# A change to a kernel

A Trainium2 kernel in raw Bass. Each change is traced through the code before it is run; then its result is given, and at the end why.

## The inputs

From the reference program:

~~~python
D_MODEL = 1024
BATCH = 1
SEQ = 1024
DEPTH = 1
DEC_BATCH = 8
DEC_SEQ = 4
PAST_LEN = 4096
PAGE_SIZE = 128
N_HEADS = 8
HEAD_DIM = 64
ATT_WIDTH = N_HEADS * HEAD_DIM
Q_BLOCK = 128
CONV_CH = D_MODEL // 2
CONV_WIDTH = 31
PEER_HEADS = 8
N_KEYS = 128
N_EXPERTS = N_KEYS * N_KEYS
PEER_KEY_DIM = 256
HALF_KEY = PEER_KEY_DIM // 2
TOPK = 16
PEER_BLOCK = 128
PLE_DIM = 256
RMS_EPS = 1e-6
LN_EPS = 1e-5
IN_SPLITS = (ATT_WIDTH, 2 * ATT_WIDTH, 3 * ATT_WIDTH, 3 * ATT_WIDTH + N_HEADS,
             3 * ATT_WIDTH + N_HEADS + CONV_CH, 3 * ATT_WIDTH + N_HEADS + 2 * CONV_CH,
             3 * ATT_WIDTH + N_HEADS + 2 * CONV_CH + D_MODEL)
IN_COLS = 3 * ATT_WIDTH + N_HEADS + 2 * CONV_CH + 2 * D_MODEL
kernel_name = 'fox_conformer_peer_hybrid_step'
F32 = jnp.float32
~~~

The reference program's inputs, by name, type and shape:

~~~text
x_prompt: float32 [1, 1024, 1024]
x_sample: float32 [8, 4, 1024]
cache_k: float32 [1, 320, 128, 8, 64]
cache_v: float32 [1, 320, 128, 8, 64]
cache_lf: float32 [1, 320, 128, 8]
state_conv: float32 [1, 8, 30, 512]
page_table: int32 [8, 32]
p_prompt: float32 [1, 1, 1024, 256]
p_sample: float32 [1, 8, 4, 256]
g_mix: float32 [1, 1024]
w_in: float32 [1, 1024, 4616]
b_f: float32 [1, 8]
w_dw: float32 [1, 31, 512]
b_dw: float32 [1, 512]
ln_g: float32 [1, 512]
ln_b: float32 [1, 512]
w_conv_proj: float32 [1, 512, 1024]
w_att_proj: float32 [1, 512, 1024]
w_out: float32 [1, 1024, 1024]
g_ffn: float32 [1, 1024]
w_pq: float32 [1, 1024, 2048]
sub_keys: float32 [1, 2, 128, 128]
exp_u: float32 [1, 16384, 1024]
exp_v: float32 [1, 16384, 1024]
g_ple: float32 [1, 1024]
w_ple: float32 [1, 256, 1024]
w_ple_gate: float32 [1, 1024, 1024]
g_final: float32 [1024]
~~~

## The kernel

This version passes the check below. Parts that the changes do not touch are left out, as marked.

~~~python
import numpy as np
import concourse.bass as bass
from concourse import mybir
from contextlib import ExitStack
F32 = mybir.dt.float32
F32R = mybir.dt.float32r
I32 = mybir.dt.int32
U32 = mybir.dt.uint32
ACT = mybir.ActivationFunctionType
ALU = mybir.AluOpType
AX = mybir.AxisListType
ds = bass.ds
P = 128
# ... lines 14 to 16 left out
NT = SEQ // P
BD, SD = 8, 4
NS = BD * SD
T = SEQ + NS
NCH = 3
CW = T // NCH
H, DH = 8, 64
AW = H * DH
AC = AW // P
HPC = P // DH
CC = 512
CK = CC // P
# ... lines 29 to 31 left out
NPAGES = 32
PH, NK, TOPK = 8, 128, 16
SLOTS = PH * TOPK
# ... lines 35 to 41 left out
COL_CB = COL_CA + CC
COL_GA = COL_CB + CC
# ... lines 44 to 48 left out
NTURN = NPAGES // QUAD
# ... lines 50 to 75 left out
class Scope:
# ... lines 77 to 93 left out
    def over(self, name, shape, dt, at):
        return self.nc.alloc_sbuf_tensor_at(f"{self.stage}_{name}", shape, dt, offset=at)
# ... lines 96 to 102 left out
def load_norm(nc, sh, io, uT):
    with Scope(nc, "load") as s:
# ... lines 105 to 107 left out
        vrow, wrow = s.sb("vrow", [NVEC, P]), s.sb("wrow", [CWID * CK, P])
# ... lines 109 to 117 left out
        rows = [P] * NT + [NS]
        @block.sync
        def _(sp):
            for t in range(NT + 1):
                if t == 2:
                    for row, v, n in ((V_MIX, io["g_mix"], KD), (V_PLE, io["g_ple"], KD),
                                      (V_BDW, io["b_dw"], CK), (V_LNG, io["ln_g"], CK), (V_LNB, io["ln_b"], CK)):
# ... lines 125 to 146 left out
        def _(pe):
# ... lines 148 to 150 left out
            n = CWID * CK
# ... lines 152 to 185 left out
        def _(dve):
# ... lines 187 to 192 left out
            for t in range(NT + 1):
# ... lines 194 to 200 left out
                if t == 0:
                    dve.wait_ge(e["vec_turned"], 1)
                    dve.tensor_copy(sh.vec[:, :], vbank[:, 0:NVEC]).then_inc(e["vec_copied"], 1)
                    dve.tensor_copy(sh.wdw[:, :], vbank[:, 64:64 + CWID * CK]).then_inc(e["vec_copied"], 1)
# ... lines 205 to 212 left out
def project_inputs(nc, sh, io, uT, u_at, qkvT, qkvS, z, keep, vtok, gp, gs, pages, at):
    w = w_view(io["w_in"])
    start = [i * P for i in range(3 * AC)]
    for c in range(CK):
        start += [COL_CB + c * P, COL_CA + c * P]
    NQ, N = 3 * AC, len(start)
    HB = BD // 2
    ZAT = 3
    NROW = 9 + NG * SD
    with Scope(nc, "inproj") as s:
        ring = s.over("w", [P, WS, KD, P], F32, at["att"])
        whigh = s.over("w_high", [P, 2, KD, P], F32R, at["y"])
        wlow = s.over("w_low", [P, 2, KD, P], F32R, at["y"] + 8 * KD * P)
        tri = s.over("tri", [P, P], F32, at["att"] + 4 * WS * KD * P)
        lftok = s.over("lftok", [P, NT + 1, H], F32, at["y"] + 16 * KD * P)
        tot, later = (s.over(x, [P, NG, H], F32, at["y"] + 16 * KD * P + 4 * (NT + 1) * H + 4 * i * NG * H)
                      for i, x in enumerate(("totals", "later")))
        past = s.over("past", [BD * PAD // 2, 2, CC], F32, at["v"])
        a = s.over("a", [H, T], F32, at["gp"])
        lfp = s.over("lf_pages", [P, NG, PAGE * H], F32, at["att"])
        run = s.over("running", [P, NG, H, PAGE], F32, at["att"] + 4 * NG * PAGE * H)
        sh.qh = qh = s.over("qh", [DH + 2, 2, SEQ], F32, at["qkv"])
        sh.kh = kh = s.over("kh", [DH + 2, 2, SEQ], F32, at["qkv"] + 8 * SEQ)
# ... lines 236 to 242 stand in the diff
        sg = s.sb("sg", [P, T])
        banks = [[s.ps(f"b{q}{c}") for c in range(NCH)] for q in range(2)]
        pb = [s.ps("p0"), s.ps("p1")]
        lb, decay = pb[1][:, 0:(NT + 1) * H], pb[1][:, 0:NG * H]
        loaded = [s.sem(f"w_loaded{j}") for j in range(WS)]
        names = ("x_high x_split w_high w_split wf_loaded wf_high wf_split ready act_freed dve_freed z_turned z_made past_loaded "
                 "past_turned past_copied runs_made zeroed tok_turned tok_copied first_stored "
                 "k_turned v_turned k_copied v_copied lf_turned lf_copied z_step z_ready exp_ready ln_ready keep_made rows_stored "
                 "pt_loaded tri_step tri_made scan_step summed later_ready excl_ready later_copied sample_copied")
        e = {n: s.sem(n) for n in names.split()}
        block = s.block()
        got = sh.lf_gathered
        def by_act(x):
            return x % 2 == 0
        def freed_before(x):
            mine = [y for y in range(x - 1) if (y - x) % 2 == 0]
            return NCH * len(mine)
        def turned_at(x):
            return [t for t in range(NT + 1) if min(x - NQ, NT) == t or (x == N - 1 and t == NT)]
        @block.sync
        def _(sp):
# ... lines 264 to 267 left out
            def store_keys(t):
                sp.wait_ge(e["k_copied"], t + 1)
                dst = io["k_prompt"][0, 0, t * P:(t + 1) * P].rearrange("p h d -> p (h d)") if t < NT \
                    else io["k_sample"][0].rearrange("b s h d -> (b s) (h d)")
                sp.dma_start(dst, kst[0:P if t < NT else NS, t % 2, :]).then_inc(sh.k_stored[t % 2], 16)
# ... lines 273 to 285 left out
            def store_head_rows():
                sp.wait_ge(e["act_freed"], NCH * AC)
                sp.wait_ge(e["dve_freed"], NCH * AC)
# ... lines 289 to 295 left out
            sp.dma_start(past[:, :, :], io["state_conv"][0].rearrange("(a b) w c -> (b w) a c", a=2)).then_inc(e["past_loaded"], 16)
            sp.dma_start(wf[:, :, :], w[:, :, QKV:QKV + H]).then_inc(e["wf_loaded"], 16)
            sp.dma_start(io["conv_sample"][0, :, 0:PAD - SD], io["state_conv"][0, :, SD:PAD]).then_inc(e["first_stored"], 16)
            for g in range(NG):
                sp.dma_start(pages.row_page[:, g:g + 1], io["page_table"][GRP * g:GRP * g + GRP].rearrange("b (n a) -> (b n) a", a=1))\
                    .then_inc(e["pt_loaded"], 16)
            pages.load_table(sp)
            for x in range(WS, N):
                load(x)
                if x == 9:
                    store_decay_rows()
                if x == 11:
                    sp.wait_ge(e["lf_copied"], 1)
                    sp.dma_start(io["lf_prompt"][0, 0].rearrange("(t p) h -> p t h", p=P), lftok[:, 0:NT, :]).then_inc(e["first_stored"], 16)
                    sp.dma_start(io["lf_sample"][0].rearrange("b s h -> (b s) h"), lftok[0:NS, NT, :]).then_inc(e["first_stored"], 16)
                if x == 13:
                    store_head_rows()
                if x >= 16:
                    store_keys(x - 16)
            sp.wait_ge(e["rows_stored"], 16 * NROW)
            sp.wait_ge(e["sample_copied"], 1)
# ... lines 317 to 323 stand in the diff
            for g in range(NG):
                sp.wait_ge(e["excl_ready"], H * (g + 1))
                sp.dma_start(sh.ex_s[g], run[:, g, :, :]).then_inc(sh.decay_stored, 16)
            sp.wait_ge(e["tok_copied"], 2)
            sp.dma_start(io["conv_sample"][0, :, PAD - SD:PAD], tok[:, :]).then_inc(sh.out_stored, 16)
            sp.dma_start(io["conv_prompt"][0, 0], tokp[:, :]).then_inc(sh.out_stored, 16)
            sp.dma_start(io["v_prompt"][0, 0].rearrange("(t p) h d -> p t (h d)", p=P), vtok[:, 0:NT, :]).then_inc(sh.out_stored, 16)
            sp.wait_ge(e["first_stored"], 48)
        @block.gpsimd
        def _(pool):
            pool.memset(keep[:, :], 1.0).then_inc(e["keep_made"], 1)
            pool.wait_ge(e["keep_made"], 1)
            pool.memset(keep[:, :].rearrange("h (b s) -> h b s", s=SD)[:, :, 0:1], 0.0).then_inc(e["keep_made"], 1)
            st = Steps(pool, e["tri_step"])
            st.link(pool.memset(tri[:, :], 1.0))
            st.link(pool.affine_select(out=tri[:, :], in_=tri[:, :], compare_op=ALU.is_ge, fill=0.0, base=0,
                                       pattern=[[-1, P]], channel_multiplier=1))
            t3 = tri[:, :].rearrange("p (b n) -> p b n", n=NPAGES)
            pool.affine_select(out=t3, in_=t3, compare_op=ALU.is_ge, fill=0.0, base=NPAGES - 1,
                               pattern=[[NPAGES, GRP], [0, NPAGES]], channel_multiplier=-1).then_inc(e["tri_made"], 1)
            for x in range(N):
                pool.wait_ge(loaded[x % WS], 16 * (x // WS) + 16)
                if x >= 2:
                    pool.wait_ge(e["ready"], NCH * (x - 1))
# ... lines 348 to 358 left out
            pool.wait_ge(e["w_split"], N)
            pool.wait_ge(e["pt_loaded"], 16 * NG)
            for g in range(NG):
                pool.indirect_dma_start(lfp[:, g, :], None, io["cache_lf"][0].rearrange("n k h -> n (k h)"),
                                        bass.IndirectOffsetOnAxis(pages.row_page[:, g:g + 1], 0)).then_inc(got[g], 16)
        @block.tensor
        def _(pe):
# ... lines 366 to 371 left out
            def turn_rows(t):
                n = P if t < NT else NS
# ... lines 374 to 379 left out
            for x in range(N):
                for c in range(NCH):
# ... lines 382 to 385 left out
                    if x >= 2:
                        pe.wait_ge(e["act_freed"] if by_act(x) else e["dve_freed"], freed_before(x) - NCH + c + 1)
                    triple(banks[x % 2][c][:, 0:CW], c, whigh[:, x % 2, :, :], wlow[:, x % 2, :, :]).then_inc(e["ready"], 1)
                    if x == N - 1 and c == 0:
# ... lines 390 to 395 left out
                if x == 1:
                    pe.wait_ge(e["past_loaded"], 16)
                    for h in range(2):
                        for c in range(CK):
# ... lines 400 to 402 left out
                if x == ZAT:
                    pe.wait_ge(e["wf_split"], 1)
                    pe.wait_ge(e["past_copied"], 2)
                    for c in range(NCH):
# ... lines 407 to 409 left out
                if x == 7:
                    pe.wait_ge(e["ln_ready"], 1)
                    pe.wait_ge(e["z_made"], NCH)
                    for t in range(NT + 1):
                        n = P if t < NT else NS
                        last = pe.transpose(lb[0:n, t * H:(t + 1) * H], z[:, t * P:t * P + n], sh.ident[0:H, 0:H])
                    last.then_inc(e["lf_turned"], 1)
                if x == NQ:
                    pe.wait_ge(e["lf_copied"], 1)
                    pe.wait_ge(e["act_freed"], NCH * NQ // 2)
                    pe.wait_ge(e["dve_freed"], NCH * NQ // 2)
                if x == N - 1:
# ... lines 422 to 427 left out
            for c in range(CK):
                pe.transpose(pb[0][0:PAD, c * P:(c + 1) * P], gp[:, c, SEQ:SEQ + PAD], sh.ident[:, :])
            for c in range(CK):
                last = pe.transpose(pb[1][0:NS, c * P:(c + 1) * P], runs[:, c * NS:(c + 1) * NS], sh.ident[:, :])
            last.then_inc(e["tok_turned"], 1)
        @block.scalar
        def _(act):
            def take_key_rows(t):
                n = P if t < NT else NS
# ... lines 437 to 439 left out
                if t >= 2:
                    act.wait_ge(sh.k_stored[t % 2], 16 * (t // 2))
                act.activation(kst[0:n, t % 2, :], pb[0][0:n, :], ACT.Copy).then_inc(e["k_copied"], 1)
            for c in range(NCH):
                act.activation(high[:, :, cols(c)], uT[:, :, cols(c)], ACT.Copy).then_inc(e["x_high"], 1)
            for x in range(N):
                if by_act(x):
                    for c in range(NCH):
                        act.wait_ge(e["ready"], NCH * x + c + 1)
# ... lines 449 to 452 left out
                        else:
                            if x > NQ and c == 0:
                                act.wait_ge(e["dve_freed"], NCH * x // 2)
# ... lines 456 to 465 left out
        def _(dve):
            def take_value_rows(t):
                n = P if t < NT else NS
                dve.wait_ge(e["v_turned"], t + 1)
                dve.tensor_copy(vtok[0:n, t, :], pb[1][0:n, :]).then_inc(e["v_copied"], 1)
            for c in range(NCH):
# ... lines 472 to 474 left out
            for h in range(2):
                for c in range(CK):
# ... lines 477 to 479 left out
            for x in range(N):
                if not by_act(x):
                    for c in range(NCH):
                        dve.wait_ge(e["ready"], NCH * x + c + 1)
# ... lines 484 to 492 left out
                        dve.wait_ge(e["act_freed"], NCH * (x // 2) + c + 1)
# ... lines 494 to 499 left out
                if x == ZAT:
                    for c in range(NCH):
# ... lines 502 to 504 left out
                    dve.wait_ge(e["z_made"], NCH)
# ... lines 506 to 524 left out
                if x == 9:
# ... lines 526 to 528 left out
                    dve.tensor_copy(lftok[0:NS, NT, :], lbt[0:NS, NT, :]).then_inc(e["lf_copied"], 1)
                if x == NQ:
                    dve.wait_ge(e["act_freed"], NCH * NQ // 2)
                    dve.wait_ge(e["dve_freed"], NCH * NQ // 2)
# ... lines 533 to 535 left out
                if x == N - 3:
# ... lines 537 to 544 left out
                if x == N - 2:
                    dve.wait_ge(e["later_ready"], NG)
                    dve.tensor_copy(flat(later), decay).then_inc(e["later_copied"], 1)
            dve.wait_ge(e["dve_freed"], NCH * N // 2)
            for c in range(CK):
                last = dve.tensor_copy(runs[:, c * NS:(c + 1) * NS].rearrange("p (b s) -> p b s", s=SD), gs[:, c, :, PAD:PAD + SD])
# ... lines 551 to 558 left out
            dve.tensor_copy(tok[:, :], pb[1][0:NS, :]).then_inc(e["tok_copied"], 1)
PAGES_AT = 191 * 1024
class Pages:
    def __init__(self, nc, s, io):
        self.io = io
        self.table, self.row_page = s.sb("table", [1, 2, BD * NPAGES], I32), s.sb("page_of_row", [P, NG], I32)
        self.ring = s.over("pages", [P, 4, QUAD, AW], F32, PAGES_AT)
        self.table_loaded = s.sem("table_loaded")
        self.page_in = [s.sem(f"pages_loaded{r}") for r in range(4)]
        self.regs = None
    def load_table(self, sp):
        pt = self.io["page_table"]
        sp.dma_start(self.table[:, 0, :], pt.rearrange("(a b) n -> a (b n)", a=1)).then_inc(self.table_loaded, 16)
        for g in range(NG):
            for b in range(GRP):
                at = GRP * NPAGES * g + b
                sp.dma_start(self.table[:, 1, at:at + GRP * (NPAGES - 1) + 1:GRP], pt[GRP * g + b:GRP * g + b + 1, :],
                             allow_slow_non_contiguous=True).then_inc(self.table_loaded, 16)
    def load_quad(self, sp, r, row, at, cache):
        sp.load(self.regs, self.table[0:1, row, at:at + QUAD])
        for p in range(QUAD):
# ... lines 580 to 592 stand in the diff
        first = isinstance(w, int) and w == 0
        for c in channels:
            wc = sh.wdw[:, c:c + 1] if first else sh.wdw[:, ds(w * CK + c, 1)]
            yp = yT[:, c, 0:SEQ]
            ys = yT[:, c, SEQ:T].rearrange("p (b s) -> p b s", s=SD)
            for at, y, x in ((c, yp, gp[:, c, 0:SEQ] if first else gp[:, c, ds(w, SEQ)]),
                             (CK + c, ys, gs[:, c, :, 0:SD] if first else gs[:, c, :, ds(w, SD)])):
                if first:
                    bdw = sh.vec[:, V_BDW + c:V_BDW + c + 1]
                    ins = dve.tensor_scalar(y, x, wc, bdw, ALU.mult, ALU.add)
                else:
                    dve.wait_ge(done[at], w)
                    ins = dve.scalar_tensor_tensor(out=y, in0=x, scalar=wc, in1=y, op0=ALU.mult, op1=ALU.add)
                ins.then_inc(done[at], 1)
    return tap
def attention(nc, sh, io, qkvS, vtok, attT, taps, pages, qkv_at, tok_at):
    L = NPAGES * PAGE
    W4 = QUAD * PAGE
    NI = NPAGES // QUAD
    RK = DH + 2
    NUN = H * NT
# ... lines 614 to 654 left out
    with Scope(nc, "att") as s:
# ... lines 656 to 665 left out
        ring = pages.ring
# ... lines 667 to 684 left out
        page_in = pages.page_in
# ... lines 686 to 699 left out
        def _(sp):
            def load_head(hd):
                b = hd % 2
                if hd >= 2:
                    sp.wait_ge(e["scores_ready"], NT * (hd - 1))
                sp.dma_start(qh[:, b, :], sh.q_s[hd]).then_inc(loaded[b], 16)
                sp.dma_start(kh[:, b, :], sh.k_s[hd]).then_inc(loaded[b], 16)
            def load_step(q):
                g, i, x = split(q)
                r = stage_of(q)
                if q >= 4:
                    g4, x4 = (q - 4) // STEPS, (q - 4) % STEPS
                    if x4 < KSTEPS:
                        sp.wait_ge(x_turned[1], t_at[1][("key", AC * (q - 4) + 3)] + 1)
                    else:
                        sp.wait_ge(e["values_done"], KSTEPS * g4 + x4 - KSTEPS + 1)
                if q % STEPS < KSTEPS:
                    pages.load_quad(sp, r, 0, (GRP * g + x) * NPAGES + QUAD * i, io["cache_k"])
                else:
                    pages.load_quad(sp, r, 1, GRP * NPAGES * g + (QUAD * i + x) * GRP, io["cache_v"])
            def load_vnew(g):
                if g:
# ... lines 722 to 728 stand in the diff
            load_vnew(0)
            for j in range(NSLOT):
                for q in keys_at(j) + values_at(j):
                    if q + 4 < NG * STEPS:
                        load_step(q + 4)
                for hd in range(2, H):
                    if j == NT * (hd - 1) - 1:
                        load_head(hd)
                for g in range(1, NG):
                    if j == base[g]:
                        load_vnew(g)
            sp.wait_ge(sh.out_stored, 48)
        @block.gpsimd
        def _(pool):
            def load_bias(g):
                if g:
                    pool.wait_ge(e["pc_made"], NI * g)
                    pool.wait_ge(e["pn_made"], g)
                for b in range(GRP):
                    for q in range(SD):
                        row = GRP * q + b
                        pool.dma_start(lg[row::GRP * SD, 0:L].rearrange("h (n k) -> h n k", k=PAGE),
                                     sh.ex_s[g, b * NPAGES:(b + 1) * NPAGES].rearrange("n h k -> h n k")).then_inc(sh.bias_loaded, 16)
# ... lines 752 to 990 left out
        def _(dve):
# ... lines 992 to 1083 left out
            for j in range(NSLOT):
# ... lines 1085 to 1101 left out
                if tap < CWID * CK:
                    taps(dve, tap // CK, (tap % CK,))
# ... lines 1104 to 1109 left out
                if tap < CWID * CK:
                    taps(dve, tap // CK, (tap % CK,))
# ... lines 1112 to 1117 left out
class QueryWeights:
    def __init__(self, nc, s, io, at):
        self.io = io
        self.w = s.over("query_w", [P, 3, KD, 2 * P], F32, at)
        self.sk = s.over("sub_keys", [P, 2, P], F32, at + 3 * 8 * KD * P)
# ... lines 1123 to 1126 left out
    def load_first(self, sp):
        sp.dma_start(self.sk[:, :, :], self.io["sub_keys"][0].rearrange("a n d -> n a d")).then_inc(self.sk_loaded, 16)
        for h in range(3):
            self.load(sp, h)
def first_tokens(nc, sh, io, attT, yT, u2A, queries):
# ... lines 1132 to 1134 left out
    with Scope(nc, "first") as s:
        uT, u_at = s.placed("uT", [P, KD, TA])
        u_low = s.over("u_low", [P, KD, TA], F32R, u_at)
# ... lines 1138 to 1145 left out
        sq, rn = s.over("sq", [P, CK, T], F32, wout_at), s.sb("rn", [P, NCH, CW])
# ... lines 1147 to 1151 left out
        g_loaded, p_loaded = ([s.sem(f"{x}_loaded{j}") for j in range(4)] for x in ("gate", "proj"))
# ... lines 1153 to 1159 left out
        def _(sp):
# ... lines 1161 to 1178 left out
            for y in range(4, NG2):
                load_gate(y)
                load_proj(y)
                if y == KD + 3:
                    sp.wait_ge(e["yT_made"], CK)
# ... lines 1184 to 1187 left out
            queries.load_first(sp)
# ... lines 1189 to 1204 left out
        def _(pe):
            def gate(y):
                pe.wait_ge(e["w_split"], y + 1)
                if y >= 2:
                    pe.wait_ge(e["sig_made"], y - 1)
                out = pb[2 * (y % 2)][:, 0:TA]
                for k in range(KD):
                    if y == 0 and k % 4 == 0:
                        pe.wait_ge(e["u_split"], k // 4 + 1)
                    pe.matmul(out, high[:, y % 2, k, :], u_high[:, k, :], start=k == 0, stop=False)
                    pe.matmul(out, low[:, y % 2, k, :], u_high[:, k, :], start=False, stop=False)
                    last = pe.matmul(out, high[:, y % 2, k, :], u_low[:, k, :], start=False, stop=k == KD - 1)
                last.then_inc(e["gate_ready"], 1)
            def means():
                for c in range(NCH):
                    for k in range(CK):
                        last = pe.matmul(mb[c][:, 0:CW], sh.ones[:, :], yT[:, k, cols(c)], start=k == 0, stop=k == CK - 1)
                    last.then_inc(e["mean_ready"], 1)
            def variance(c):
# ... lines 1224 to 1226 left out
                for k in range(CK):
                    last = pe.matmul(vb[c][:, 0:CW], sh.ones[:, :], sq[:, k, cols(c)], start=k == 0, stop=k == CK - 1)
                last.then_inc(e["var_ready"], 1)
            def project(y):
# ... lines 1231 to 1234 left out
                if y == KD:
                    pe.wait_ge(e["yT_made"], CK)
# ... lines 1237 to 1256 left out
            for y in range(NG2):
                gate(y)
                if 1 <= y <= NCH:
# ... lines 1260 to 1269 left out
        def _(act):
# ... lines 1271 to 1283 left out
            def silu(k):
                if k == 0:
                    act.wait_ge(e["scaled"], NCH * CK)
                    act.wait_ge(e["var_ready"], NCH)
                act.activation(sq[:, k, :], yT[:, k, :], ACT.Sigmoid, bias=sh.vec[:, V_LNB + k:V_LNB + k + 1]).then_inc(e["made"], 1)
            for c in range(NCH):
                squares(c)
            for y in range(NG2):
                if 2 <= y <= 1 + NCH:
                    root_y(y - 2)
                if y == 6:
                    for k in range(CK):
# ... lines 1296 to 1307 left out
        def _(dve):
# ... lines 1309 to 1312 left out
            def centre(c):
                dve.wait_ge(e["mean_ready"], c + 1)
                for k in range(CK):
                    last = dve.scalar_tensor_tensor(out=yT[:, k, cols(c)], in0=mb[c][:, 0:CW], scalar=-1.0 / CC,
# ... lines 1317 to 1324 left out
            def invert_y(c):
                dve.wait_ge(e["var_ready"], c + 1)
                dve.tensor_scalar(rn[:, c, :], vb[c][:, 0:CW], 1.0 / CC, LN_EPS, ALU.mult, ALU.add).then_inc(e["var_taken"], 1)
                dve.wait_ge(e["var_taken"], c + 1)
                dve.reciprocal(rn[:, c, :], rn[:, c, :]).then_inc(e["inverted_y"], 1)
            def scale_y(c):
                dve.wait_ge(e["centred"], NCH)
                dve.wait_ge(e["rooted_y"], c + 1)
                for k in range(CK):
# ... lines 1334 to 1340 left out
            for y in range(NG2):
                i = y % KD
                if 1 <= y <= NCH:
                    invert_y(y - 1)
                if 3 <= y <= 2 + NCH:
                    scale_y(y - 3)
                if y == 7:
                    for k in range(CK):
# ... lines 1349 to 1378 left out
REP = P // NS
def experts(nc, sh, io, attT, yT, mix_at, u2A, u2_at, queries):
    NU, NV = 8, 8
    LEAD = 2
# ... lines 1383 to 1385 left out
    NUNIT = PH * NT + 2
    NTOK = P * NT + NS
    rows = [P] * NT + [NS]
    def tile_of(n):
        return min(n // PH, NT)
    def last_unit(t):
        return min(PH * t + PH, NUNIT) - 1
# ... lines 1393 to 1407 left out
    def tail_step(t, x):
        if t == NT - 1:
            return tail_at(t) + (0, 0, 0, 1, 1, 1, 1, 1, 2)[x]
        if x == 0 and t < 3:
            return v_end(t) + (2, 1, 1)[t]
        return tail_at(t) + (TAIL[x] if t < NT else 0)
    SUM, NORM, TURN, GATE0, GATE1, PLE0, PLE1, ROOT2, FINISH = range(9)
    VX = TOPK * NUNIT - LAG
    def v_slot(v):
# ... lines 1417 to 1421 left out
        return U, at - NV, u_in[at - NV], TOPK * NUNIT // NU + lap, (None if lap == 0 else v - NU - NV)
# ... lines 1423 to 1426 left out
    NKC = 2 * PH
# ... lines 1428 to 1448 left out
    def place(piece, slot):
        kind, x = piece
        until = {"gate": slot + 1, "proj": slot + 2, "out": out_slot(x | 1) + 2}.get(kind, slot + 1)
# ... lines 1452 to 1459 left out
    for slot in range(late_score_slot(NKC - 1) + 1):
# ... lines 1461 to 1466 left out
        for x in range(NHALF):
            if mix_slot(x) == slot:
                place(("gate", x), slot)
# ... lines 1470 to 1485 left out
    with Scope(nc, "exp") as s:
# ... lines 1487 to 1501 left out
        spread = s.over("spread", [P, 4, NS * NS], F32, u2_at)
# ... lines 1503 to 1510 left out
        u2B = s.over("late_u2", [P, KD, TB], F32, late_at)
        kwA, sk = queries.w, queries.sk
        qA, stA = s.over("first_q", [P, 2, TA], F32, m_at), s.over("first_score_rows", [P, 2, NA, 2 * P], F32, m_at + 8 * TA)
        xB, uO = s.over("late_x", [P, 2, D], F32, work_at), s.over("late_n", [P, 2, D], F32, work_at + 8 * D)
        gain, junk = s.over("late_gain", [P, D], F32, work_at + 16 * D), s.over("late_junk", [P, D], F32, work_at + 20 * D)
        at = s.end - 4 * (KD + PK + 2) * D
        wg = s.over("w_gate", [P, KD, D], F32, at)
        wp = s.over("w_ple", [P, PK, D], F32, at + 4 * KD * D)
        h2 = s.over("h", [P, 2, D], F32, at + 4 * (KD + PK) * D)
        at = mix_at
        woB, kwB = s.over("late_w_out", [P, KD, D], F32, at), s.over("late_query_w", [P, 2, KD, 2 * P], F32, at)
        stB, qB = s.over("late_score_rows", [P, 2, NLATE, 2 * P], F32, at + 16 * KD * P), s.over("late_q", [P, 2, TB], F32, work_at)
        u3, u3T = s.over("u3", [P, D], F32, at), s.over("u3T", [P, KD, P], F32, at + 4 * D)
        sg, mix = s.over("sg", [P, D], F32, at + 8 * D), s.over("mix", [P, D], F32, at + 12 * D)
        yout, gfin = s.over("y_out", [P, D], F32, at + 16 * D), s.over("g_final", [P, D], F32, at + 20 * D)
        pT = s.over("p_turned", [P, PK, P], F32, at + 24 * D)
# ... lines 1527 to 1549 left out
        spread4 = spread[:, :, :].rearrange("p g (m c) -> p g m c", c=NS)
        QS = NS // 4
# ... lines 1552 to 1559 left out
        def first_stored(h):
            return scores_stored[h % 2], 16 * (h // 2 + 1)
        def late_scores_stored(h):
            return scores_stored[h % 2], 8 * PH + 32 * (h // 2 + 1)
        def stored_rows(l):
            return late_stored[l % 2], 32 * (l // 2 + 1)
        def sample_rows(x):
            return [(x[g * NS:g * NS + QS], g) for g in range(4)]
        @block.sync
        def _(sp):
            def load_scores(n):
                t = tile_of(n)
                if t < NT:
                    sp.wait_ge(*(first_stored if t < NA else late_scores_stored)(n - PH * t))
                elif n == PH * NT:
                    for h in (PH - 2, PH - 1):
# ... lines 1576 to 1579 left out
                if t < NT:
                    h = n - PH * t
                    sp.dma_start(dst, sh.s_s[t, :, 2 * P * h:2 * P * h + 2 * P]).then_inc(sc_loaded[n % 3], 16)
                else:
                    for r in range(REP):
                        h = 2 * r + n - PH * NT
                        sp.dma_start(dst[r * NS:(r + 1) * NS], sh.s_s[t, 0:NS, 2 * P * h:2 * P * h + 2 * P]).then_inc(sc_loaded[n % 3], 16)
            def load_x(t):
# ... lines 1588 to 1593 left out
                else:
                    for r in range(REP):
                        sp.dma_start(xst[r * NS:(r + 1) * NS, :], sh.x_s[t, 0:NS]).then_inc(e["x_loaded"], 16)
            def load_weights():
# ... lines 1598 to 1600 left out
                for h in (PH - 2, PH - 1):
# ... lines 1602 to 1637 left out
            def load_late_w(i):
                if i >= 2:
                    made(sp, "proj", 4 * (i - 2) + 3)
                for at, w, k, col in ((0, io["w_in"], KD, COL_GA), (8, io["w_att_proj"], AC, 0),
                                      (12, io["w_in"], KD, COL_GC), (20, io["w_conv_proj"], CK, 0)):
# ... lines 1643 to 1675 left out
            for n in range(LAST + 1):
                if n + 3 < NUNIT:
                    load_scores(n + 3)
                for h in range(6, PH):
# ... lines 1680 to 1688 left out
                for t in range(NT):
                    if n == PH * t + 1:
# ... lines 1691 to 1699 left out
                for h in range(PH):
# ... lines 1701 to 1704 left out
                for t in range(NT + 1):
# ... lines 1706 to 1709 left out
                    if n == tail_step(t, FINISH):
# ... lines 1711 to 1713 left out
        def _(pool):
            pool.iota(iota[:, :], [[1, NC_]], base=0, channel_multiplier=0, allow_small_or_imprecise_dtypes=True)\
                .then_inc(e["iota_made"], 1)
            def gather_u(n, k):
# ... lines 1718 to 1722 left out
                h = n - PH * tile_of(n)
# ... lines 1724 to 1731 left out
            def gather_v(v):
# ... lines 1733 to 1738 left out
                if before is None:
                    pool.wait_ge(e["u_free"], TOPK * NUNIT)
                elif before >= 0:
                    pool.wait_ge(e["v_free"], before + 1)
                each = NS if t < NT else QS
# ... lines 1744 to 1747 left out
            for n in range(NTICK):
# ... lines 1749 to 1751 left out
                for k in range(TOPK):
                    if n < NUNIT:
# ... lines 1754 to 1761 left out
        def _(pe):
# ... lines 1763 to 1808 left out
            def late_gate(x):
# ... lines 1810 to 1813 left out
                out = take("gate", x)
# ... lines 1815 to 1866 left out
            def turn_small(t, src, base):
                if t < NT:
                    return pe.transpose(tb[:, base:base + P], src[:, t % 2, :], sh.ident[:, :])
                for r in range(REP):
                    rr_ = slice(r * NS, (r + 1) * NS)
                    last = pe.matmul(tb[rr_, base:base + NS], src[rr_, t % 2, 0:NS], sh.ident[rr_, rr_], start=True, stop=True)
# ... lines 1873 to 1883 left out
            def weigh(v):
                t, m = min(v // P, NT), (v - P * min(v // P, NT)) // 4
                final = m == (NS if t < NT else QS) - 1
# ... lines 1887 to 1894 left out
                for f in range(2):
                    for g in range(4):
                        ring, at, sem, lap, before = v_slot(v + g)
                        x = pe.matmul(yb[f][g * NS:(g + 1) * NS, :], spread4[:, g, m, :], ring[:, at, f * 512:(f + 1) * 512],
# ... lines 1899 to 1918 left out
            def gate(t, f):
                pe.wait_ge(e["u3T_made"], t + 1)
                pe.wait_ge(e["pT_made"], t + 1)
                pe.wait_ge(e["wg_scaled"], KD)
                pe.wait_ge(e["weights_loaded"], 48)
                if f == 1:
                    pe.wait_ge(e["sg_made"], 2 * t + 1)
                half = slice(f * 512, (f + 1) * 512)
                for k in range(KD):
                    last = pe.matmul(wb[(0, 2)[f]][:, :], u3T[:, k, :], wg[:, k, half], start=k == 0, stop=k == KD - 1)
                last.then_inc(e["gate_ready"], 1)
                for k in range(PK):
                    last = pe.matmul(wb[(1, 0)[f]][:, :], pT[:, k, :], wp[:, k, half], start=k == 0, stop=k == PK - 1)
                last.then_inc(e["ple_ready"], 1)
            turn_sub_keys()
            for kind, n in EARLY:
                if kind == "q":
                    query(n)
                else:
                    score(n)
            for n in range(LAST + 1):
                for t in range(NT + 1):
                    if n == last_unit(t):
                        turn_indices(t)
                for k in range(TOPK):
                    v = TOPK * n + k - LAG
                    if 0 <= v < NTOK:
                        if v % P == 0:
# ... lines 1947 to 1958 stand in the diff
        @block.scalar
        def _(act):
            def take_query(n):
                made(act, "q", n)
                if n >= 2:
                    made(act, "s", n - 2)
                b = bank_of[("q", n)]
                act.activation(qA[:, n % 2, :], bank[b][:, 0:TA], ACT.Copy).then_inc(bank_free[b], 1)
            def take_scores(n):
                h, a = n // 2, n % 2
                made(act, "s", n)
                if h >= 2:
                    act.wait_ge(*first_stored(h - 2))
                b = bank_of[("s", n)]
                t0 = 1 if h < 3 else 0
                if t0:
                    act.activation(sc[:, h, a, :], bank[b][:, 0:P], ACT.Copy)
                act.activation(stA[:, h % 2, t0:NA, a * P:(a + 1) * P], bank[b][:, t0 * P:TA].rearrange("p (t n) -> p t n", n=P), ACT.Copy)\
                    .then_inc(bank_free[b], 1)
                if a:
                    evicted(act, "s", n - 1)
# ... lines 1980 to 1992 left out
            def take_late_scores(y):
# ... lines 1994 to 2002 left out
                if f:
                    last = act.activation(stB[0:NS, h % 2, NLATE - 1, a * P:(a + 1) * P], bank[b][0:NS, 2 * P:3 * P], ACT.Copy)
                last.then_inc(bank_free[b], 1)
                if a and f:
# ... lines 2007 to 2011 left out
                    act.dma_start(sh.s_s[NT, 0:NS, at], stB[0:NS, h % 2, NLATE - 1, :]).then_inc(scores_stored[h % 2], 16)
            def late_sigmoid(x):
                made(act, "gate", x)
                if x >= 2:
                    evicted(act, "proj", x - 2)
                b = bank_of[("gate", x)]
# ... lines 2018 to 2070 left out
            def spread_weights(t):
# ... lines 2072 to 2075 left out
                each = NS if t < NT else QS
                act.activation(spread[:, :, 0:(each - 1) * (NS + 1) + 1:NS + 1],
# ... lines 2078 to 2093 left out
            def normalize(t):
                act.wait_ge(e["inverted"], t + 1)
                if t == 0:
                    for h in (PH - 2, PH - 1):
# ... lines 2098 to 2124 left out
            for n in range(LEAD):
                gates(n)
            for n in range(LAST + 1):
                for t in range(NT):
                    if n == PH * t + PH:
                        take_x(t + 1)
                if 1 <= n <= NUNIT:
# ... lines 2132 to 2141 left out
                if n + LEAD < NUNIT:
                    gates(n + LEAD)
                if n == WLOAD + 2:
                    scale_gate()
                for t in range(NT + 1):
                    if n == tail_step(t, SUM):
                        root(t)
                    if n == tail_step(t, NORM):
                        normalize(t)
                    if n == tail_step(t, TURN):
                        take_turned(t)
                    if n == tail_step(t, GATE0):
                        open_gate(t, 0)
                    if n == tail_step(t, GATE1):
                        open_gate(t, 1)
                    if n == tail_step(t, ROOT2):
                        root_again(t)
        @block.vector
        def _(dve):
            st = Steps(dve, e["chain"])
            dve.wait_ge(e["iota_made"], 1)
            def pick(n):
                t, h = tile_of(n), n - PH * tile_of(n)
# ... lines 2165 to 2210 left out
                        st.need(st.n - 3)
                    st.did(dve.scalar_tensor_tensor(out=picked[:, k % 4, :], in0=iota[:, :], scalar=tif[:, k:k + 1],
                                                    in1=cidx[:, :], op0=ALU.is_equal, op1=ALU.mult,
                                                    accum_out=ef[:, t % 2, h * TOPK + k:h * TOPK + k + 1]))
                st.need()
                dve.tensor_copy(idx[:, t % 2, h * TOPK:(h + 1) * TOPK], ef[:, t % 2, h * TOPK:(h + 1) * TOPK])\
                    .then_inc(e["idx_ready"], 1)
            def dot(n):
                t = tile_of(n)
                dve.wait_ge(e["xb_made"], t + 1)
                for k in range(TOPK):
                    r = TOPK * n + k
                    dve.wait_ge(u_in[r % NU], 16 * (r // NU) + 16)
                    row = U[:, r % NU, :]
                    dve.tensor_tensor_reduce(out=row, in0=xb[:, :], in1=row, scale=1.0, scalar=0.0, op0=ALU.mult,
                                             op1=ALU.add, accum_out=dots[:, n % 2, k:k + 1]).then_inc(e["u_free"], 1)
                    if k % 4 == 3:
                        front(4 * n + k // 4)
            def late_weigh(x):
                i, c, r = x // 4, x // 2 % 2, x % 2
                evicted(dve, "gate", x)
# ... lines 2232 to 2237 stand in the diff
            def late_sum(l):
                n, b = rows[NA + l], l % 2
                dve.wait_ge(late_x[b], 16 * (l // 2 + 1))
                for f in range(2):
                    half = slice(f * 512, (f + 1) * 512)
                    made(dve, "out", 2 * l + f)
                    p = bank_of[("out", 2 * l + f)]
                    dve.tensor_tensor(xB[0:n, b, half], bank[p][0:n, :], xB[0:n, b, half], ALU.add).then_inc(bank_free[p], 1)
                evicted(dve, "out", 2 * l)
                evicted(dve, "out", 2 * l + 1)
                dve.tensor_tensor_reduce(out=junk[0:n, :], in0=xB[0:n, b, :], in1=xB[0:n, b, :], scale=1.0, scalar=0.0,
                                         op0=ALU.mult, op1=ALU.add, accum_out=late_ssq[0:n, l:l + 1]).then_inc(e["late_squared"], 1)
                dve.wait_ge(e["late_squared"], l + 1)
                dve.tensor_scalar(late_ssq[0:n, l:l + 1], late_ssq[0:n, l:l + 1], 1.0 / D, RMS_EPS, ALU.mult, ALU.add)                    .then_inc(e["late_shifted"], 1)
            def late_norm(l):
                n, b = rows[NA + l], l % 2
                dve.wait_ge(e["late_rooted"], l + 1)
                dve.reciprocal(late_r[0:n, l:l + 1], late_ssq[0:n, l:l + 1]).then_inc(e["late_inverted"], 1)
                dve.wait_ge(e["late_inverted"], l + 1)
                if l == 0:
                    dve.wait_ge(e["late_gain_loaded"], 16)
# ... lines 2259 to 2272 left out
            def weights(n):
                t, h = tile_of(n), n - PH * tile_of(n)
# ... lines 2275 to 2282 left out
            def take_indices(t):
# ... lines 2284 to 2286 left out
                w = P if t < NT else NS
# ... lines 2288 to 2305 left out
                dve.tensor_tensor(mix[:, half], wb[(1, 0)[f]][:, :], sg[:, half], ALU.mult).then_inc(e["mixed"], 1)
                dve.wait_ge(e["mixed"], 2 * t + f + 1)
                dve.tensor_tensor(h2[:, t % 2, half], mix[:, half], h2[:, t % 2, half], ALU.add).then_inc(e["added"], 1)
            def square_again(t):
                h = h2[:, t % 2, :]
                dve.wait_ge(e["added"], 2 * t + 2)
                dve.tensor_tensor_reduce(out=mix[:, :], in0=h, in1=h, scale=1.0, scalar=0.0, op0=ALU.mult,
                                         op1=ALU.add, accum_out=ssq[:, 1, t:t + 1]).then_inc(e["square2_made"], 1)
                dve.wait_ge(e["square2_made"], t + 1)
                dve.tensor_scalar(ssq[:, 1, t:t + 1], ssq[:, 1, t:t + 1], 1.0 / D, RMS_EPS, ALU.mult, ALU.add).then_inc(e["shifted2"], 1)
            def finish(t):
                dve.wait_ge(e["rooted2"], t + 1)
                dve.reciprocal(rr[:, 1, t:t + 1], ssq[:, 1, t:t + 1]).then_inc(e["inverted2"], 1)
                dve.wait_ge(e["inverted2"], t + 1)
                if t >= 1:
                    dve.wait_ge(y_stored, 16 * t)
                dve.scalar_tensor_tensor(out=yout[:, :], in0=h2[:, t % 2, :], scalar=rr[:, 1, t:t + 1], in1=gfin[:, :],
                                         op0=ALU.mult, op1=ALU.mult).then_inc(e["y_made"], 1)
            made(dve, "sub", 0)
            b = bank_of[("sub", 0)]
            dve.tensor_copy(skT[:, :, :], bank[b][:, 0:2 * P].rearrange("p (a n) -> p a n", n=P)).then_inc(bank_free[b], 1)
# ... lines 2327 to 2334 stand in the diff
                    if n == last_unit(t):
                        take_indices(t)
                    if n == tail_step(t, SUM):
                        add_sums(t)
                    if n == tail_step(t, NORM):
                        invert(t)
                    if n == tail_step(t, PLE0):
                        add_ple(t, 0)
                    if n == tail_step(t, PLE1):
                        add_ple(t, 1)
                        square_again(t)
                    if n == tail_step(t, FINISH):
# ... lines 2347 to 2352 stand in the diff
        sh.ident, sh.ones, sh.zeros = s.sb("ident", [P, P]), s.sb("ones", [P, P]), s.sb("zeros", [P, 512])
        sh.vec, sh.wdw, sh.bf = s.sb("vec", [P, NVEC]), s.sb("wdw", [P, CWID * CK]), s.sb("bf", [H, 1])
        sh.q_s = nc.dram_tensor("q_rows", (H, DH + 2, SEQ), F32, kind="Internal").ap()
        sh.k_s = nc.dram_tensor("k_rows", (H, DH + 2, SEQ), F32, kind="Internal").ap()
        sh.cum_s = nc.dram_tensor("cum_rows", (2, NG, H, GRP * SD), F32, kind="Internal").ap()
        sh.ex_s = nc.dram_tensor("decay_rows", (NG, P, H, PAGE), F32, kind="Internal").ap()
        sh.u_f = nc.dram_tensor("normed_features", (P, KD, T), F32, kind="Internal").ap()
        sh.h_s = nc.dram_tensor("residual_rows", (NT + 1, P, D), F32, kind="Internal").ap()
        sh.x_s = nc.dram_tensor("normed_rows", (NT + 1, P, D), F32, kind="Internal").ap()
        sh.s_s = nc.dram_tensor("score_rows", (NT + 1, P, 2 * PH * P), F32, kind="Internal").ap()
        sh.bias_loaded = s.sem("bias_loaded")
        sh.k_stored = [s.sem(f"k_stored{b}") for b in range(2)]
        sh.head_loaded = [s.sem(f"head_loaded{b}") for b in range(2)]
        sh.v_stored, sh.out_stored, sh.decay_stored = (s.sem(x) for x in ("v_stored", "out_stored", "decay_stored"))
        sh.lf_gathered = [s.sem(f"lf_gathered{g}") for g in range(NG)]
        sh.u_loaded = [s.sem(f"u_loaded{i}") for i in range(8)]
        sh.v_loaded = [s.sem(f"v_loaded{i}") for i in range(8)]
        with Scope(nc, "mix") as m:
            attT, att_at = m.placed("attT", [P, AC, T])
            yT, y_at = m.placed("yT", [P, CK, T])
            with Scope(nc, "heads") as hd:
                gp, gp_at = hd.placed("gp", [P, CK, PAD + SEQ])
                gs = hd.sb("gs", [P, CK, BD, PAD + SD])
                qkvS, keep = hd.sb("qkvS", [P, 3 * AC, NS]), hd.sb("keep", [H, NS])
                vtok, v_at = hd.placed("vtok", [P, NT + 1, AW])
                taps = conv_taps(sh, [hd.sem(f"conv_done{k}") for k in range(2 * CK)], gp, gs, yT)
                pages = Pages(nc, hd, io)
                with Scope(nc, "qkv") as q:
# ... lines 2381 to 2384 left out
                    project_inputs(nc, sh, io, uT, u_at, qkvT, qkvS, z, keep, vtok, gp, gs, pages,
                                   dict(att=att_at, y=y_at, v=v_at, gp=gp_at, qkv=qkv_at))
                attention(nc, sh, io, qkvS, vtok, attT, taps, pages, qkv_at, u_at + 4 * KD * T + 12 * KD * H + 2048)
            region, u2_at = m.placed("first_u2", [P, 4, NS * NS])
            u2A = m.over("u2A", [P, KD, TA], F32, u2_at)
# ... lines 2390 to 2392 left out
_INS = ["x_prompt", "x_sample", "cache_k", "cache_v", "cache_lf", "state_conv", "page_table", "p_prompt", "p_sample",
        "g_mix", "w_in", "b_f", "w_dw", "b_dw", "ln_g", "ln_b", "w_conv_proj", "w_att_proj", "w_out", "g_ffn", "w_pq",
        "sub_keys", "exp_u", "exp_v", "g_ple", "w_ple", "w_ple_gate", "g_final"]
_OUTS = [("y_prompt", (1, SEQ, D)), ("y_sample", (BD, SD, D)), ("k_prompt", (1, 1, SEQ, H, DH)),
         ("v_prompt", (1, 1, SEQ, H, DH)), ("lf_prompt", (1, 1, SEQ, H)), ("conv_prompt", (1, 1, PAD, CC)),
         ("k_sample", (1, BD, SD, H, DH)), ("v_sample", (1, BD, SD, H, DH)), ("lf_sample", (1, BD, SD, H)),
         ("conv_sample", (1, BD, PAD, CC))]
# ... lines 2400 to 2415 left out
~~~

## The check

Each version is built for the chip and then run in the instruction-level simulator with its race detector on. The run must end, and the outputs must be finite and agree with the reference within bounds. A version can fail by a data race, a semaphore race, a deadlock, NaN or inf, wrong values, a read of memory that it has not written, or a refusal by the build. The simulator fills memory that was never written with NaN and refuses most reads of bytes that still belong to an earlier tile.

## Change 1, to the kernel above

~~~diff
--- before.py
+++ after.py
@@ -236,7 +236,7 @@
         wf, wfh, wfl = s.sb("wf", [P, KD, H]), s.sb("wf_high", [P, KD, H], F32R), s.sb("wf_low", [P, KD, H], F32R)
         high, high_at = s.placed("x_high", [P, KD, T], F32R)
         tok, tokp = s.over("tok", [NS, CC], F32, high_at + 2048), s.over("tokp", [PAD, CC], F32, high_at + 2048 + 4 * CC)
-        runs = s.over("runs", [P, CK * NS], F32, high_at + 16 * CC)
+        runs = s.over("runs", [P, CK * NS], F32, high_at)
         low = s.over("x_low", [P, KD, T], F32R, u_at)
         cum, cum_at = s.placed("cum", [H, T])
         kst = s.over("k_rows", [P, 2, AW], F32, cum_at)
@@ -317,7 +317,11 @@
             for hd in range(2):
                 sp.dma_start(qh[:, hd, :], sh.q_s[hd]).then_inc(sh.head_loaded[hd], 16)
                 sp.dma_start(kh[:, hd, :], sh.k_s[hd]).then_inc(sh.head_loaded[hd], 16)
-            for t in range(N - 16, NT + 1):
+            for t in range(N - 16, NT - 1):
+                store_keys(t)
+            sp.wait_ge(e["ready"], NCH * N)
+            pages.load_first(sp)
+            for t in range(NT - 1, NT + 1):
                 store_keys(t)
             sp.wait_ge(e["v_copied"], NT + 1)
             sp.dma_start(io["v_sample"][0].rearrange("b s h d -> (b s) (h d)"), vtok[0:NS, NT, :]).then_inc(sh.v_stored, 16)
@@ -580,13 +584,10 @@
             page = sp.snap(self.regs[p], min_val=0, max_val=cache.shape[1] - 1)
             sp.dma_start(self.ring[:, r, p, :], cache[0, ds(page, 1)].rearrange("a k h d -> k (a h d)"))\
                 .then_inc(self.page_in[r], 16)
-    def load_first(self, sp, k_stored):
+    def load_first(self, sp):
         self.regs = [sp.alloc_register(f"page{p}") for p in range(QUAD)]
         sp.wait_ge(self.table_loaded, 16 * (BD + 1))
-        for q in range(4):
-            if q == 3:
-                sp.wait_ge(k_stored[0], 16 * (NT // 2 + 1))
-                sp.wait_ge(k_stored[1], 16 * (NT // 2))
+        for q in range(3):
             self.load_quad(sp, q, 0, q * NPAGES, self.io["cache_k"])
 def conv_taps(sh, done, gp, gs, yT):
     def tap(dve, w, channels=range(CK)):
@@ -722,7 +723,9 @@
                     sp.wait_ge(e["new_weighed"], g)
                 sp.dma_start(vnew[:, :, :], io["v_sample"][0, GRP * g:GRP * g + GRP].rearrange("b s h d -> s b (h d)"))\
                     .then_inc(e["vnew_loaded"], 16)
-            pages.load_first(sp, sh.k_stored)
+            sp.wait_ge(sh.k_stored[0], 16 * (NT // 2 + 1))
+            sp.wait_ge(sh.k_stored[1], 16 * (NT // 2))
+            pages.load_quad(sp, 3, 0, 3 * NPAGES, io["cache_k"])
             for g in range(NG):
                 sp.dma_start(cnew[:, g:g + 1], sh.cum_s[0, g].rearrange("h (x a) -> (h x) a", a=1)).then_inc(e["cnew_loaded"], 16)
             sp.wait_ge(sh.v_stored, 16)
@@ -1947,12 +1950,14 @@
                             turn_weights(v // P)
                         if v % 4 == 3:
                             weigh(v - 3)
+                    if n == tail_step(NT - 1, GATE0) and k == 7:
+                        gate(NT - 1, 0)
                     if k % 4 == 3:
                         front(4 * n + k // 4)
                 for t in range(NT + 1):
                     if n == tail_step(t, TURN):
                         turn_normed(t)
-                    if n == tail_step(t, GATE0):
+                    if n == tail_step(t, GATE0) and t != NT - 1:
                         gate(t, 0)
                     if n == tail_step(t, GATE1):
                         gate(t, 1)
@@ -2232,6 +2237,9 @@
                 made(dve, "proj", x)
                 b = bank_of[("proj", x)]
                 m = mB[:, i, late_cols(c)]
+                if x == 0:
+                    for h in (PH - 2, PH - 1):
+                        dve.wait_ge(*first_stored(h))
                 if x >= 4 and r:
                     dve.wait_ge(e["late_mixed"], x // 2 - 1)
                 dve.tensor_tensor(tmpB[x // 2 % 2] if r else m, bank[b][:, 0:CB], sgB[:, x % 2, :], ALU.mult).then_inc(bank_free[b], 1)
@@ -2327,8 +2335,6 @@
             for n in range(LEAD):
                 pick(n)
             for n in range(LAST + 1):
-                if n + LEAD < NUNIT:
-                    pick(n + LEAD)
                 if 1 <= n <= NUNIT:
                     weights(n - 1)
                 for t in range(NT + 1):
@@ -2347,6 +2353,8 @@
                         finish(t)
                 if n < NUNIT:
                     dot(n)
+                if n + LEAD < NUNIT:
+                    pick(n + LEAD)
 def program(nc, io):
     with Scope(nc, "all") as s:
         sh = Shared()
~~~

### Trace

1. Hunks in order.
 - `runs` moves from `high_at + 16 * CC` to `high_at`.
 - The sync stream of `project_inputs` stores keys 4..6, waits `ready` at `NCH * N`, calls `pages.load_first(sp)`, then stores keys 7 and 8.
 - `load_first` loads quads 0..2 and loses its `k_stored` waits.
 - `attention` takes those waits and loads quad 3.
 - The PE issues `gate(NT - 1, 0)` at k == 7 of its tick instead of after the k loop.
 - `late_weigh(0)` gains waits on `first_stored(6)` and `first_stored(7)`.
 - The DVE calls `pick(n + LEAD)` at the end of its tick instead of the start.

2. Does the new `runs` overlap anything live? It is CK*NS*4 = 512 bytes, high_at..+512. `tok` begins at +2048 and takes 2048 bytes; `tokp` takes +4096..+6144. No overlap there. Underneath lies `x_high`, k = 0, columns 0..127, which the PE reads for every x. The DVE writes `runs` after `dve.wait_ge(e["dve_freed"], NCH * N // 2)`. N = 12 + 8 = 20, so the value is 30. x = 19 is odd, so its three chunks are the last DVE frees, and each follows `dve.wait_ge(e["ready"], NCH * x + c + 1)`, up to 60. Those matmuls have completed by then, so this closes.

3. Where do quads 0..2 land? `ring` starts at 195584. With QUAD = 4 (the constant is left out, but QUAD * PAGE = 512 fits the four-page use) a slot is 4*512*4 = 8192 bytes, so slots 0..2 cover 195584..220160 and slot 3 runs to 228352. The layout before `high` is partly left out. The old `load_first` guarded only q == 3 against the `k_rows` stores, in a version that passes the race detector, so `kst` at `cum_at` starts at or above 220160. `cum` shares that start and `sg` follows, so both are also above slots 0..2. `high` ends at `cum_at` (33792 bytes), so high_at is about 186368 or more.

4. Is `high` free when the quads arrive? `sp.wait_ge(e["ready"], NCH * N)` is 60, the last matmul of x = 19, c = 2. The skill page on TensorE states that matmuls complete in program order, so all earlier reads of `high` are done, those for `z` included. ACT's writes and the splitting reads precede the matmuls. `tokp` ends at high_at + 6144. The `sg` bound puts high_at no higher than 229376 − 8448 − 33792 = 187136, so `tokp` ends by 193280, below 195584. At its old place, high_at + 8192, `runs` could reach 195840 and meet slot 0; at high_at it cannot.

5. Can the sync queue block itself at that wait? The PE needs all weights, and `load(x)` has run for all x. Key rows turn at x = 12 + t, with 7 and 8 at x = 19. ACT's row 7 waits `k_stored[1]` at 48 (keys 1, 3, 5); row 8 waits `k_stored[0]` at 64 (0, 2, 4, 6). The first loop, `range(4, NT - 1)`, issues 4, 5, 6 before the wait. No cycle.

6. Table and registers: `load_table` issues 1 + 8 copies, 144 increments, which is `16 * (BD + 1)`. It is issued before the weight loop. `self.regs` is allocated in one block and used by `load_quad` in the next; nothing printed frees a register at the end of a block. Quad 3 in `attention` waits `k_stored` 80 and 64: five even keys, four odd. Each slot's `page_in` still gets four increments of 16, so its consumers' counts hold.

7. `gate(NT - 1, 0)` at k == 7: the tuple `(0, 0, 0, 1, ...)` puts TURN at a tick n0 and GATE0 at n0 + 1. The gate waits `u3T_made` 8, made by ACT's `take_turned(7)` in tick n0, after the PE's `turn_normed(7)` at the end of n0. Nothing in ACT's tick n0 needs the PE's tick n0 + 1. It writes `wb[0]` and `wb[1]` while `weigh` accumulates in `yb`. Previous reads of `wb` by `add_ple(6, ...)` precede `invert(7)` on the DVE and hence `u3T_made` 8. The gate runs once, since the later call excludes t == NT - 1. The bank map of `wb` is left out.

8. Moved `pick`: do readers still get their units in time? `dot(n)` and `gather_u(n)` need pick(n), now at the end of tick n − 2. `take_indices(t)` at tick 8t + 7 needs unit 8t + 7, picked at the end of tick 8t + 5. For t = 8, unit 65 is picked at tick 63. `load_scores(n + 3)` reuses the slot of pick(n), and pick(n + 2) needs the load from sync tick n − 1. All hold. `idx[:, t % 2]` is rewritten two tiles later, as it was.

9. Could ACT and the DVE now wait on each other? ACT's `gates(n + 2)` needs pick(n + 2), which now follows the whole DVE tick n. ACT's tail calls come after `gates`. If a DVE tail call in tick n needs an ACT tail call of the same tick, that is a cycle: `invert(t)` needs `root(t)`, and `add_ple(t, 0)` needs `open_gate(t, 0)`. For t = 7, SUM and NORM do share a tick. Unit 63's `weights` run at tick 64, so that tail starts at 64 or later, where n + 2 ≥ 66 = NUNIT and neither `gates` nor `pick` is called. t = 8 is later still. For t < 7 the offsets come from `TAIL`, left out; separate ticks for root/invert and open/add are required. The special tuple for t = 7 suggests compression of a list spread over ticks, but this is not proved here.

10. Other ACT work that `dot(n)` needs through `front`: after `gates` the printed ACT loop has only `scale_gate` and tails, so ACT's front pieces stand before `gates(n + 2)`. `weights(n - 1)` likewise needs gates(n − 1), from tick n − 3. No cycle there.

11. Did the early pick order other memory? Old pick(n + 2) waited for a score load, which waited for `first_stored`. `late_weigh` writes `mB`, apparently in the region at `m_at` that `stA` stores read. The new `dve.wait_ge(*first_stored(h))` asks 16*(3 + 1) = 64 on each parity: exactly the four first stores per parity. Late stores, counted from 64, come after late scores and so after `late_weigh(0)`; they cannot meet this wait. The explicit wait replaces the lost one. The h = 6, 7 stores belong to ACT's score pieces for heads 6 and 7, ahead of `late_weigh(0)`.

12. Weighing: the riskiest new access is the page DMA over `x_high`, closed by `sp.wait_ge(e["ready"], NCH * N)`. The residual risk is a deadlock through the unseen `TAIL`, with a hidden bank or alias next. No printed line leads to a failure, so the forecast is a pass.

Verdict before the run: it passes the check (chance of passing: 74 in 100).

### Result

The version passed the check. It also gave the right result on a Trainium2 chip.

## Why change 1 passed

A near version failed with a data race:

~~~text
RaceCondition: Single-core race (core 0)
WRITE(exp_late_m) without proper synchronization with prior op READ(exp_first_score_rows_13937) that updates exp_scores_stored1 to 64, but this WRITE only waited on exp_scores_stored1 >= 48 since its last clear or decrement (2 increments before that are not counted). The prior op is SDMA packets on HWDGE queue of Activation (qActDynamicHW) engines 0,1,2,3,4,5,6,7,8,9,10,11,12,13,14,15 (#7 on engine 0).
[cut]
~~~

From that version to this one:

~~~diff
--- before.py
+++ after.py
@@ -2238,4 +2238,7 @@
                 b = bank_of[("proj", x)]
                 m = mB[:, i, late_cols(c)]
+                if x == 0:
+                    for h in (PH - 2, PH - 1):
+                        dve.wait_ge(*first_stored(h))
                 if x >= 4 and r:
                     dve.wait_ge(e["late_mixed"], x // 2 - 1)
~~~

The delicate place is where the DVE writes the late `m` buffer. The stores of the first score rows still read `stA`, and the message shows that `exp_late_m` and `exp_first_score_rows` share bytes.

Before the change, `pick(n + LEAD)` ran before `dot(n)`. It needs that unit's score load, and `load_scores` waits `first_stored` for the head, so an early pick ordered the store as well. With `pick` after `dot(n)`, whose `front` calls run the late pieces, that order holds only from the late pieces of the next tick on.

The near version shows this. Its write had waited only for `exp_scores_stored1 >= 48`, while the read, a store on the Activation queue, brings the count to 64. By the code, 48 is `first_stored(5)` and 64 is `first_stored(7)`. Likely the write ran in `dot(5)`, after the pick of unit 6 and before that of unit 7; the slot table is left out.

`dve.wait_ge(*first_stored(h))` for h = 6 and 7 asks 64 on each parity before `late_weigh(0)` writes. Late stores come after `late_weigh(0)`, as step 11 says, so only the four first stores per parity can meet it. The deciding rule, from the message and code: here the writer must wait for the reading DMA's full count, or for work issued behind such a wait, as the early `pick` did. The skill's DMA page asks for the full count of completion increments too.

The trace in hindsight. The forecast was right. Step 11 decided it: it named the `mB` write over `stA`, the order lost with the moved `pick`, and the value 64 on both parities. The message confirms the overlap that step 11 could only call apparent.

One statement in step 9 is inexact: for t < 3 the SUM tick is the printed `v_end(t) + (2, 1, 1)[t]`, not a `TAIL` offset. Step 12 ranked the page DMA over `x_high` as riskiest; the near run's only shown fault is the one step 11 closed.

Steps 3, 7, 9 and 11 rested partly on left-out lines: the layout, the bank map of `wb`, the list `TAIL`, and the place of the h = 6, 7 stores. The pass settles the deadlock doubt of step 9 and the `wb` doubt of step 7 in the simulator, and the chip run gave the right result.

To carry over. When a call containing waits moves later on an engine, list what those waits ordered for the writes it now follows, DMA reads of aliased buffers included, and check that each is still ordered, by waits that remain or by an explicit wait at the full count.
